# A change to a kernel

A Trainium2 kernel in raw Bass. Each change is traced through the code before it is run; then its result is given, and at the end why.

## The inputs

From the reference program:

~~~python
D_MODEL = 1024
BATCH = 1
SEQ = 512
DEPTH = 1
CHUNK = 64
EPS = 1e-6
D_RNN = 1024
RNN_BLOCKS = 8
RNN_BW = D_RNN // RNN_BLOCKS
CONV_W = 4
RG_C = 8.0
GLA_HEADS = 4
GLA_DK = 128
GLA_DV = 256
GLA_RANK = 16
GLA_TAU = 16.0
N_EXPERTS = 128
TOP_K = 8
D_EXPERT = 256
D_SHARED = 256
ROUTED_SCALE = 2.5
MOE_BLOCK = 64
IN_SPLITS = (D_RNN, D_RNN, GLA_HEADS * GLA_DK, GLA_HEADS * GLA_DK, GLA_HEADS * GLA_DV, GLA_HEADS * GLA_DV, GLA_RANK, D_MODEL, D_MODEL)
N_IN = 2 * D_RNN + 2 * GLA_HEADS * GLA_DK + 2 * GLA_HEADS * GLA_DV + GLA_RANK + 2 * D_MODEL
kernel_name = 'hybrid_rglru_gla_moe_adaln_encoder'
_drawn_inputs = setup_inputs
def setup_inputs(seed: int = 0) -> dict:
    key = jax.random.key(seed)
    ks = jax.random.split(key, 32)
    L, D = DEPTH, D_MODEL
    def nrm(k, shape, scale):
        return jax.random.normal(k, shape, jnp.float32) * scale
    def gain(k, shape):
        return 1.0 + 0.02 * jax.random.normal(k, shape, jnp.float32)
    a_pow = jax.random.uniform(ks[12], (L, D_RNN), jnp.float32, minval=0.9, maxval=0.999)
    a0 = a_pow ** (1.0 / RG_C)
    rg_lambda = jnp.log(a0) - jnp.log1p(-a0)
    return {
        'x': nrm(ks[0], (BATCH, SEQ, D), 1.0),
        'c': nrm(ks[1], (BATCH, D), 1.0),
        'ada_w': nrm(ks[2], (L, D, 6 * D), 0.5 * D ** -0.5),
        'ada_b': nrm(ks[3], (L, 6 * D), 0.02),
        'norm1_g': gain(ks[4], (L, D)),
        'w_in': nrm(ks[5], (L, D, N_IN), D ** -0.5),
        'conv_w': nrm(ks[6], (L, CONV_W, D_RNN), CONV_W ** -0.5),
        'conv_b': nrm(ks[7], (L, D_RNN), 0.02),
        'rg_wa': nrm(ks[8], (L, RNN_BLOCKS, RNN_BW, RNN_BW), RNN_BW ** -0.5),
        'rg_ba': nrm(ks[9], (L, D_RNN), 0.02),
        'rg_wx': nrm(ks[10], (L, RNN_BLOCKS, RNN_BW, RNN_BW), RNN_BW ** -0.5),
        'rg_bx': nrm(ks[11], (L, D_RNN), 0.02),
        'rg_lambda': rg_lambda,
        'gla_w_up': nrm(ks[13], (L, GLA_RANK, GLA_HEADS * GLA_DK), GLA_RANK ** -0.5),
        'gla_b_up': nrm(ks[14], (L, GLA_HEADS * GLA_DK), 0.02),
        'gla_norm_g': gain(ks[15], (L, GLA_HEADS, GLA_DV)),
        'w_branch_a': nrm(ks[16], (L, D_RNN, D), D_RNN ** -0.5),
        'w_branch_b': nrm(ks[17], (L, GLA_HEADS * GLA_DV, D), (GLA_HEADS * GLA_DV) ** -0.5),
        'w_out': nrm(ks[18], (L, D, D), D ** -0.5),
        'norm2_g': gain(ks[19], (L, D)),
        'router_w': nrm(ks[20], (L, D, N_EXPERTS), D ** -0.5),
        'router_b': nrm(ks[21], (L, N_EXPERTS), 0.01),
        'exp_w_gu': nrm(ks[22], (L, N_EXPERTS, D, 2 * D_EXPERT), D ** -0.5),
        'exp_w_down': nrm(ks[23], (L, N_EXPERTS, D_EXPERT, D), D_EXPERT ** -0.5),
        'shared_w_gu': nrm(ks[24], (L, D, 2 * D_SHARED), D ** -0.5),
        'shared_w_down': nrm(ks[25], (L, D_SHARED, D), D_SHARED ** -0.5),
        'final_g': gain(ks[26], (D,)),
    }
def setup_inputs(seed=0):
    import zlib
    import numpy as np
    out = dict(_drawn_inputs(seed))
    spreads = {}
    factors = {'norm1_g': 3.348,
     'rg_ba': 49.061,
     'rg_bx': 37.958,
     'gla_b_up': 7.915,
     'gla_norm_g': 22.325,
     'final_g': 7.63,
     'conv_b': 4.903,
     'norm2_g': 6.638,
     'router_b': 4.176}
    for name, (base, spread) in spreads.items():
        noise = np.random.default_rng([zlib.crc32(name.encode()), seed]).standard_normal(out[name].shape)
        drawn = base * np.exp(spread * noise) if base else spread * noise
        out[name] = __import__('jax').numpy.asarray(drawn.astype(out[name].dtype))
    for name, factor in factors.items():
        out[name] = (out[name] * factor).astype(out[name].dtype)
    return out
~~~

## The kernel

This version passes the check below. Parts that the changes do not touch are left out, as marked.

~~~python
from contextlib import ExitStack
import concourse.bass as bass
from concourse import mybir
ALU = mybir.AluOpType
ACT = mybir.ActivationFunctionType
F32 = mybir.dt.float32
F32R = mybir.dt.float32r
BF16 = mybir.dt.bfloat16
U32 = mybir.dt.uint32
AX_X = mybir.AxisListType.X
P = 128
T = 512
TT = T // P
D = 1024
KT = D // P
NC = 512
CHUNK = 64
NCHUNK = T // CHUNK
HEADS = 4
DK = 128
DV = 256
RANK = 16
RNN_BLOCKS = 8
CONV_W = 4
RG_C = 8.0
EPS = 1e-6
E = 128
# ... lines 28 to 36 stand in the diff
ADA_AFTER = {("ya", 0): (4, 5), ("ga", 1): (6, 7), ("ya", 1): (8, 9), ("out", 0): (10, 11)}
PIECES = 4
PK = KT // PIECES
SPLITS = 5
# ... lines 41 to 79 left out
def layer_program(nc, x, c, ada_w, ada_b, norm1_g, w_in, conv_w, conv_b, rg_wa, rg_ba, rg_wx, rg_bx,
# ... lines 81 to 86 left out
    with ExitStack() as ctx:
        def sb(name, shape, dt=F32, where=ctx):
            return where.enter_context(nc.sbuf_tensor(name, shape, dt))
        def sem(name):
            return ctx.enter_context(nc.semaphore(name))
        psum = ctx.enter_context(nc.psum_tensor("psum", [P, BANKS, NC], F32))
        u2_dram = nc.dram_tensor("u2_rows", (T, D), F32, kind="Internal").ap()
        sum_dram = nc.dram_tensor("expert_sum", (T + P, D), F32, kind="Internal").ap()
        x_tok = sb("x_tok", [P, TT, D])
        ident = sb("ident", [P, P])
# ... lines 97 to 99 left out
        iota_row = sb("iota_row", [P, P])
        block_start = sb("block_start", [P, TABLE])
# ... lines 102 to 104 left out
        stat = sb("stat", [P, 8])
        rstd = sb("rstd", [P, 8])
        mods = sb("mods", [P, 8, NC])
        g2_row = mods[:, 6:8, :].rearrange("p a b -> p (a b)")
        row_a = sb("row_a", [P, D])
        tmp_tok = sb("tmp_tok", [P, 2, D])
# ... lines 111 to 117 stand in the diff
        w_hi = sb("w_hi", [P, SPLITS, PK, NC], F32R, mix)
        w_lo = sb("w_lo", [P, SPLITS, PK, NC], F32R, mix)
        raw_part = ExitStack()
        oT = sb("oT", [P, KT, T], F32, raw_part)
        gate_w = sb("gate_w", [P, 2, RNN_BLOCKS, P], F32, raw_part)
        raw_part.close()
        o_hi = sb("o_hi", [P, KT, T], F32R, mix)
        o_lo = sb("o_lo", [P, KT, T], F32R, mix)
# ... lines 126 to 129 left out
        er = x_tok[:, 0:2].rearrange("p t (a n) -> p (t a) n", a=2)
        qT = x_tok[:, 2:4].rearrange("p t (a n) -> p (t a) n", a=2)
# ... lines 132 to 140 left out
        t1, t2 = tmp_tok[:, 1, 0:T], tmp_tok[:, 1, T:2 * T]
# ... lines 142 to 144 left out
        c_col = sb("c_col", [P, KT], F32, mix)
        decay = sb("decay", [P, HEADS, NCHUNK], F32, mix)
        later = sb("later", [P, P], F32, mix)
        in_chunk = sb("in_chunk", [P, 2], F32, mix)
# ... lines 149 to 177 stand in the diff
        expert_of = mods[0:1, 2, 0:TABLE].bitcast(U32)
        live_of = mods[0:1, 3, 0:TABLE].bitcast(U32)
        pick = scores[:, 0:2].bitcast(BF16).rearrange("p a (b n) -> p (a b) n", b=2)
# ... lines 181 to 199 stand in the diff
        act_emptied = sem("act_emptied")
        dve_emptied = sem("dve_emptied")
        act_own = sem("act_own")
# ... lines 203 to 209 left out
        piece_in = [sem(f"piece_in{p}") for p in range(PIECES)]
# ... lines 211 to 222 left out
        sums1, sums2, sums3 = [sem(f"sums{i}") for i in (1, 2, 3)]
# ... lines 224 to 243 left out
        nb_ready = sem("nb_ready")
        over_ready = sem("over_ready")
        tables_ready = sem("tables_ready")
# ... lines 247 to 267 stand in the diff
        scattered = sem("scattered")
        experts_done = sem("experts_done")
        found = sem("found")
        add_ready = sem("add_ready")
        step_done = sem("step_done")
        sum_started = sem("sum_started")
        h2_res = sem("h2_res")
        sum_in = sem("sum_in")
        out_ready = sem("out_ready")
        stored = sem("stored")
        def bank(name):
            return psum[:, J[name] % BANKS, :]
# ... lines 280 to 307 left out
        S = {name: n for n, name in enumerate(split_names)}
# ... lines 309 to 315 left out
        def split_hi(act, name):
            for p in range(PIECES):
                act.wait_ge(piece_in[p], 16 * (C[name] + 1))
                before = PIECES * S[name] + p - SPLITS
                if before >= 0:
                    m, q = divmod(before, PIECES)
                    if q < PIECES - 1:
                        act.wait_ge(split_used, (PIECES - 1) * m + q + 1)
                    else:
                        wait_job(act, last_job(split_names[m]))
                act.activation(w_hi[:, place_of(name, p)], raw(p), ACT.Copy).then_inc(hi_ready, 1)
        def split_lo(dve, name):
            for p in range(PIECES):
                at = place_of(name, p)
                dve.wait_ge(hi_ready, PIECES * S[name] + p + 1)
                dve.tensor_tensor(w_lo[:, at], raw(p), w_hi[:, at].bitcast(F32), ALU.subtract).then_inc(pieces_done, 1)
        sgu_w = ring[:, 0]
# ... lines 333 to 340 stand in the diff
        moe_bank = lambda n: psum[:, n, :]
        def live_blocks(eng, ask=True):
            with eng.Fori(0, SPANS) as span:
                live_span = eng.value_load(live_of[0:1, bass.ds(span * (SPAN * UNROLL), 1)], min_val=0, max_val=1)
                with eng.If(live_span > 0):
                    with eng.Fori(0, SPAN) as group:
                        i = span * SPAN + group
                        for s in range(UNROLL):
                            b = i * UNROLL + s
                            if not ask:
                                yield i, s, b
                                continue
                            live = eng.value_load(live_of[0:1, bass.ds(b, 1)], min_val=0, max_val=1)
                            with eng.If(live > 0):
                                yield i, s, b
                    eng.nop()
        block = ctx.enter_context(nc.Block())
        @block.sync
        def _(sp):
            for n, (name, src) in enumerate(chunks):
                for p in range(PIECES):
                    if n:
                        sp.wait_ge(pieces_done, PIECES * (n - 1) + p + 1)
                    sp.dma_start(raw(p), src[:, PK * p:PK * p + PK]).then_inc(piece_in[p], 16)
            sp.wait_ge(pieces_done, PIECES * len(chunks))
            sp.dma_start(sgu_w, k_major(shared_w_gu[0])).then_inc(shared_in[0], 16)
            sp.wait_ge(m_split, KT)
            sp.dma_start(sdown_w, shared_w_down[0].rearrange("(j p) n -> p j n", p=P)).then_inc(shared_in[1], 16)
# ... lines 369 to 403 stand in the diff
                sp.wait_ge(out_ready, t + 1)
                sp.dma_start(out[0].rearrange("(t p) d -> p t d", p=P)[:, t], x_tok[:, t]).then_inc(stored, 16)
            sp.wait_ge(stored, 16 * TT)
        @block.gpsimd
        def _(pool):
# ... lines 409 to 412 left out
            own(pool.memset(ident[:], 0.0))
# ... lines 414 to 425 left out
            own(pool.iota(iota_row[:], [[1, P]], base=0, channel_multiplier=0, allow_small_or_imprecise_dtypes=True))
            own(pool.iota(block_start[:], [[P, TABLE]], base=0, channel_multiplier=0, allow_small_or_imprecise_dtypes=True))
            own(pool.iota(dummy_row[:], [[0, 1]], base=T + 1, channel_multiplier=1, allow_small_or_imprecise_dtypes=True))
            own(pool.memset(later[CHUNK:P, 0:CHUNK], 0.0))
            pool.nop().then_inc(consts_ready, 1)
            wait_job(pool, ("out", 1, TT - 1))
            pool.memset(xg[:], 0.0).then_inc(xg_zero, 1)
            own(pool.iota(tok_cols[:, :, 0:1], [[0, TT], [0, 1]], base=1, channel_multiplier=1, allow_small_or_imprecise_dtypes=True))
            own(pool.iota(tok_cols[:, :, 1:2], [[P, TT], [0, 1]], base=0, channel_multiplier=0, allow_small_or_imprecise_dtypes=True))
            pool.nop().then_inc(xg_zero, 1)
            for t in range(2):
# ... lines 437 to 468 stand in the diff
            own = Own(act, act_own)
            act.dma_start(c_col[:], c.rearrange("o (k p) -> p (o k)", p=P), allow_slow_non_contiguous=True).then_inc(c_in, 16)
            act.dma_start(x_first, x_rows).then_inc(x_in, 16)
            act.dma_start(vec_rows[CW:CW + 32, :], conv_w[0].rearrange("j (k p) -> (j k) p", p=P)).then_inc(rows_in, 16)
            for at, v in ((CB, conv_b), (BA, rg_ba), (BX, rg_bx), (LAM, rg_lambda)):
                act.dma_start(vec_rows[at:at + 8, :], v.rearrange("o (k p) -> (o k) p", p=P)).then_inc(rows_in, 16)
            act.dma_start(vec_rows[GN:GN + 8, :], gla_norm_g[0].rearrange("h (k p) -> (h k) p", p=P)).then_inc(rows_in, 16)
            act.dma_start(row_a[:], norm1_g.broadcast_to([P, D])).then_inc(small_in, 16)
            act.dma_start(sh1sc1[:].rearrange("p a n -> p (a n)"), ada_b[:, 0:4 * NC].broadcast_to([P, 4 * NC])).then_inc(small_in, 16)
# ... lines 478 to 483 left out
            act.activation(c_col[:], c_col[:], ACT.Silu).then_inc(c_ready, 1)
            act.wait_ge(x_in, 16)
            for t in range(TT):
                if t:
                    act.wait_ge(sums1, t)
                act.activation(tmp_tok[:, 0], x_first[:, t], ACT.Square, accum_out=stat[:, t:t + 1]).then_inc(sums1, 1)
            act.wait_ge(sums1, TT)
            act.wait_ge(consts_ready, 1)
            act.activation(rstd[:, 0:TT], stat[:, 0:TT], ACT.Sqrt, bias=eps[:], scale=1.0 / D).then_inc(roots1, 1)
            act.wait_ge(small_in, 16 * SMALL)
            act.activation(wlr_hi[:], wlr[:], ACT.Copy).then_inc(lr_split, 1)
            for t in range(TT):
                for g in range(2):
                    wait_job(act, ("uT", t, g))
                    act.activation(uT_hi[:, 4 * g:4 * g + 4, t * P:(t + 1) * P], bank(("uT", t, g)).rearrange("p (k n) -> p k n", k=4), ACT.Copy).then_inc(u_hi, 1)
            split_hi(act, ("v", 0))
            wait_job(act, "lr")
            act.activation(lrT[0:RANK, :], bank("lr")[0:RANK, :], ACT.Copy).then_inc(act_emptied, 1)
# ... lines 502 to 588 left out
            for gate, y in (("gb", "yb"), ("ga", "ya")):
                for j in range(KT):
# ... lines 591 to 600 left out
                    if j == 3:
                        if gate == "ga":
                            act.wait_ge(hg_split, KT)
                            act.dma_start(mods[:].rearrange("p a n -> p (a n)"), ada_b[:, 4 * NC:12 * NC].broadcast_to([P, 8 * NC])).then_inc(mods_in, 16)
                        split_hi(act, (gate, 1))
                if gate == "gb":
                    split_hi(act, ("ga", 0))
                    wait_job(act, ("yb", KT - 1))
                    for j in range(KT):
                        act.wait_ge(gated, j + 1)
                        act.activation(o_hi[:, j], hgT[:, j], ACT.Copy).then_inc(hg_hi, 1)
            wait_job(act, ("ga", KT - 1))
            for j in range(KT):
# ... lines 614 to 616 left out
                act.activation(uT_hi[:, j], mT[:, j], ACT.Copy).then_inc(m_hi, 1)
            split_hi(act, ("out", 1))
            act.dma_start(row_a[:], norm2_g.broadcast_to([P, D])).then_inc(n2_in, 16)
            act.wait_ge(h_res, TT)
            wait_emptied(act, ("ada", 11))
            act.dma_start(router[:], k_major(router_w[0])).then_inc(router_in, 16)
# ... lines 623 to 629 stand in the diff
                act.wait_ge(u2_ready, t + 1)
                act.dma_start(u2_dram.rearrange("(t p) d -> p t d", p=P)[:, t], tmp_tok[:, t % 2]).then_inc(u2_out[t % 2], 16)
                for g in range(2):
                    wait_job(act, ("u2T", t, g))
                    act.activation(u2T[:, 4 * g:4 * g + 4, t * P:(t + 1) * P], bank(("u2T", t, g)).rearrange("p (k n) -> p k n", k=4), ACT.Copy).then_inc(act_emptied, 1)
            for t in range(TT):
                wait_job(act, ("router", t))
                act.activation(scores[:, t], bank(("router", t))[:, 0:E], ACT.Sigmoid).then_inc(act_emptied, 1)
            act.dma_start(row_a[:], final_g.rearrange("(o d) -> o d", o=1).broadcast_to([P, D])).then_inc(fg_in, 16)
            for t in range(TT):
# ... lines 640 to 642 left out
                act.activation(sgate, bank(("sgu", t))[:, 0:DE], ACT.Silu).then_inc(sgate_ready, 1)
            for t in range(TT):
                wait_job(act, ("shT", t))
                act.activation(shT[:, :, t * P:(t + 1) * P], bank(("shT", t))[:, 0:2 * P].rearrange("p (j n) -> p j n", j=2), ACT.Copy).then_inc(act_emptied, 1)
            for n in range(2):
                for t in range(TT):
                    wait_job(act, ("sdown", n, t))
# ... lines 650 to 687 stand in the diff
        def _(dve):
            own = Own(dve, dve_own)
            tt, ts, stt = dve.tensor_tensor, dve.tensor_scalar, dve.scalar_tensor_tensor
# ... lines 691 to 693 left out
            def ada_sum(i, acc):
# ... lines 695 to 697 left out
                for p in range(PIECES):
                    dve.wait_ge(piece_in[p], 16 * (c0 + 1))
                    if p:
                        dve.wait_ge(pieces_done, PIECES * c0 + p)
# ... lines 702 to 705 left out
                    stt(acc, raw(p)[:, 1], c_col[:, PK * p + 1:PK * p + 2], acc, ALU.mult, ALU.add).then_inc(pieces_done, 1)
            def ada_row(i, row):
                wait_job(dve, ("ada", i))
                tt(row, bank(("ada", i)), row, ALU.add).then_inc(dve_emptied, 1)
# ... lines 710 to 720 left out
            def u_lo(t):
                for g in range(2):
                    dve.wait_ge(u_hi, 2 * t + g + 1)
                    at = uT_lo[:, 4 * g:4 * g + 4, t * P:(t + 1) * P]
# ... lines 725 to 963 left out
            ts(sel[:, 0], bank("bstart_row")[:, 0:E], float(P), 1.0, ALU.mult, ALU.add).then_inc(dve_emptied, 1)
            wait_emptied(dve, "bstart_row")
            ts(over[:], block_start[:], n_col[:, 3:4], None, ALU.is_ge).then_inc(over_ready, 1)
# ... lines 967 to 979 left out
            ts(expert_row[:, 0:TABLE], bank("table")[0:1, 0:TABLE], float(E - 1), None, ALU.min).then_inc(dve_emptied, 1)
# ... lines 981 to 983 left out
            own(tt(fresh_row[:, 1:TABLE], expert_row[:, 1:TABLE], expert_row[:, 0:TABLE - 1], ALU.not_equal))
            own.settle()
            own(tt(fresh_row[:, 0:TABLE], fresh_row[:, 0:TABLE], live_row, ALU.mult))
            own.settle()
            own(dve.tensor_copy(fresh_of, fresh_row[:, 0:TABLE]))
            own.settle()
            own(dve.tensor_tensor_scan(live_row, fresh_row[:, 0:TABLE], fresh_row[:, 0:TABLE], -1.0, ALU.add, ALU.bypass))
            own.settle()
            own(dve.tensor_copy(order_of, live_row))
            dve.wait_ge(xg_zero, 2)
            own(dve.tensor_copy(pick_cols[:, :, 0:2], tok_cols[:]))
            own.settle()
            dve.nop().then_inc(tables_ready, 1)
            def pick_rows(n):
# ... lines 998 to 1007 stand in the diff
                dve.wait_ge(found, 4 * n + 1)
                stt(got[:, 5:6], got[:, 0:1], -1.0, got[:, 1:2], ALU.add, ALU.add).then_inc(found, 1)
                dve.wait_ge(found, 4 * n + 2)
                stt(got[:, 6:7], got[:, 5:6], 0.0, dummy_row[:], ALU.is_lt, ALU.mult).then_inc(found, 1)
# ... lines 1012 to 1052 stand in the diff
                own(own2)
                own.settle()
                tt(x_tok[:, t], x_tok[:, t], sum_tok[:, t], ALU.add).then_inc(h2_res, 1)
            dve.wait_ge(fg_in, 16)
            for t in range(TT):
# ... lines 1058 to 1060 left out
                stt(x_tok[:, t], x_tok[:, t], rstd[:, t:t + 1], row_a[:], ALU.mult, ALU.mult).then_inc(out_ready, 1)
        @block.tensor
        def _(pe):
# ... lines 1064 to 1069 left out
            def product(name, lhs, rhs, dst=None, tiles=KT):
                start_job(name)
                dst = bank(name) if dst is None else dst
                for k in range(tiles):
                    mm = pe.matmul(dst, lhs(k), rhs(k), start=(k == 0), stop=(k == tiles - 1))
                end_job(mm)
            def turn(name, src, tiles):
                start_job(name)
                for i, k in enumerate(tiles):
                    mm = pe.transpose(bank(name)[:, i * P:(i + 1) * P], src(k), ident[:])
                end_job(mm)
            def split_jobs(name, names, acts_hi, acts_lo, tokens_out):
                for j, job in enumerate(names):
                    start_job(job)
                    cols = slice(j * P, (j + 1) * P)
                    for k in range(KT):
# ... lines 1086 to 1088 left out
                        at = place_of(name, p)
                        for n, (w, acts) in enumerate(((w_hi, acts_hi), (w_hi, acts_lo), (w_lo, acts_hi))):
                            lhs, rhs = w[:, at, k % PK], acts[:, k]
                            lhs, rhs = (rhs[:, cols], lhs) if tokens_out else (lhs[:, cols], rhs)
                            mm = pe.matmul(bank(job), lhs, rhs, start=(k == 0 and n == 0), stop=(k == KT - 1 and n == 2))
# ... lines 1094 to 1117 left out
            for k in range(KT):
                for n, (w, acts) in enumerate(((wlr_hi, uT_hi), (wlr_hi, uT_lo), (wlr_lo, uT_hi))):
                    mm = pe.matmul(bank("lr")[0:RANK, :], w[:, k], acts[:, k], start=(k == 0 and n == 0), stop=(k == KT - 1 and n == 2))
# ... lines 1121 to 1130 left out
            for h in range(HEADS):
                for t in range(TT):
                    at = h * NCHUNK + 2 * t
                    mm = pe.matmul(bank("tot")[:, at:at + 2], la[:, t, h * DK:(h + 1) * DK], in_chunk[:], start=True, stop=True)
# ... lines 1135 to 1137 left out
            for n in range(NCHUNK + 1):
                if n < NCHUNK:
                    t, lo = n // 2, (n % 2) * CHUNK
                    wait_emptied(pe, ("k", t))
                    for g in range(2):
                        start_job(("kv", n, g))
                        for h in range(2 * g, 2 * g + 2):
                            mm = pe.matmul(bank(("kv", n, g))[:, (h % 2) * DV:(h % 2 + 1) * DV], er[lo:lo + CHUNK, t, h * DK:(h + 1) * DK],
                                           v_tok[lo:lo + CHUNK, t, h * DV:(h + 1) * DV], start=True, stop=True)
                        end_job(mm)
                if n >= 1:
# ... lines 1149 to 1152 left out
                    for j in range(KT):
                        mm = pe.matmul(bank(("o", m))[:, j * CHUNK:(j + 1) * CHUNK], state[:, m % 2, j // 2, (j % 2) * P:(j % 2 + 1) * P],
# ... lines 1155 to 1198 left out
            for t in range(TT):
                for i in range(t + 1):
                    mm = pe.matmul(bank("pos")[:, t * E:(t + 1) * E], tri[:] if i == t else ones_b[:], mask_b[:, i], start=(i == 0), stop=(i == t))
            end_job(mm)
            pe.wait_ge(nb_ready, 1)
            product("bstart_col", lambda k: tri[:], lambda k: nb_rep[:, 0:1], dst=bank("bstart_col")[:, 0:1], tiles=1)
            product("bstart_row", lambda k: nb_rep[:], lambda k: tri[:], dst=bank("bstart_row")[:, 0:E], tiles=1)
            pe.wait_ge(over_ready, 1)
            product("table", lambda k: ones_b[:, 0:1], lambda k: over[:], dst=bank("table")[0:1, 0:TABLE], tiles=1)
# ... lines 1208 to 1210 left out
            pe.wait_ge(shared_in[1], 16)
            wait_emptied(pe, ("shT", TT - 1))
            for n in range(2):
# ... lines 1214 to 1264 stand in the diff
def kernel(**inputs):
    import numpy as _np
    import concourse.bacc as _bacc
    from concourse import mybir as _mybir
# ... lines 1269 to 1275 left out
    result = nc.dram_tensor("result", (1, T, D), _mybir.dt.float32, kind="ExternalOutput").ap()
# ... lines 1277 to 1279 left out
~~~

## The check

Each version is built for the chip and then run in the instruction-level simulator with its race detector on. The run must end, and the outputs must be finite and agree with the reference within bounds. A version can fail by a data race, a semaphore race, a deadlock, NaN or inf, wrong values, a read of memory that it has not written, or a refusal by the build. The simulator fills memory that was never written with NaN and refuses most reads of bytes that still belong to an earlier tile.

## Change 1, to the kernel above

~~~diff
--- before.py
+++ after.py
@@ -28,9 +28,11 @@
 TOP_K = 8
 DE = 256
 MOE_BLOCKS = (T * TOP_K - E) // P + E
-UNROLL, SPAN = 3, 6
+UNROLL, SPAN = 4, 4
 SPANS = -(-MOE_BLOCKS // (UNROLL * SPAN))
-TABLE = SPANS * SPAN * UNROLL + UNROLL
+AHEAD = 3
+TABLE = SPANS * SPAN * UNROLL + 2 * UNROLL
+HALVES = 3
 ROUTED_SCALE = 2.5
 BANKS = 8
 W_RX, W_RG, W_Q, W_K, W_V, W_OG, W_LR, W_GA, W_GB = 0, 1024, 2048, 2560, 3072, 4096, 5120, 5136, 6160
@@ -111,7 +113,11 @@
         ring_place = ExitStack()
         ring = sb("ring", [P, 2, KT, NC], F32, ring_place)
         ring_place.close()
-        gu_hi = sb("gu_hi", [P, 2, KT, 2 * DE], F32R)
+        ew_place = ExitStack()
+        ew_hi = sb("ew_hi", [P, 2, 2 * HALVES, D], F32R, ew_place)
+        ew_place.close()
+        mix_floor = ExitStack()
+        sb("mix_floor", [P, 2 * KT, NC], F32, mix_floor)
         mix = ExitStack()
         uT_hi = sb("uT_hi", [P, KT, T], F32R, mix)
         uT_lo = sb("uT_lo", [P, KT, T], F32R, mix)
@@ -149,29 +155,33 @@
         state = tmp_tok[:, :, :].rearrange("p s (h v) -> p s h v", h=HEADS)
         CW, CB, BA, BX, LAM, GN = 0, 32, 40, 48, 56, 64
         mix.close()
+        mix_floor.close()
         moe = ExitStack()
-        gu_lo = sb("gu_lo", [P, 2, KT, 2 * DE], F32R, moe)
-        gu_raw = sb("gu_raw", [P, KT, 2 * DE], F32, moe)
-        w_dn = sb("w_dn", [P, UNROLL, 2, D], F32, moe)
+        sb("under_ew_hi", [P, 2, 2 * HALVES, D], F32, moe)
+        ew_lo = sb("ew_lo", [P, 2, 2 * HALVES, D], F32R, moe)
+        ew_raw = sb("ew_raw", [P, 2 * HALVES, D], F32, moe)
         rows_place = ExitStack()
         u2T = sb("u2T", [P, KT, T], F32, rows_place)
         rows_place.close()
-        xT_hi = sb("xT_hi", [P, KT, P], F32R, moe)
-        xT_lo = sb("xT_lo", [P, KT, P], F32R, moe)
-        over_rest = sb("over_rest", [P, KT, P * 2], F32, moe)
-        xg = sb("xg", [P, UNROLL, D], F32, moe)
-        xT = sb("xT", [P, KT, P], F32, moe)
-        y_rows = sb("y_rows", [P, D], F32, moe)
-        router = sb("router", [P, KT, E], F32, moe)
+        xT_hi = sb("xT_hi", [P, 2, KT, P], F32R, moe)
+        xT_lo = sb("xT_lo", [P, 2, KT, P], F32R, moe)
+        xg = sb("xg", [P, 2, D], F32, moe)
+        y_rows = tmp_tok
+        w_left = ew_raw[:, 3, 0:TT * E].rearrange("p (t e) -> p t e", t=TT)
+        router = ew_raw[:, 4].rearrange("p (k e) -> p k e", k=KT)
+        square = ew_raw[:, 5]
         bias_row = sb("bias_row", [P, E], F32, moe)
         scores = sb("scores", [P, TT, E], F32, moe)
         sel = sb("sel", [P, TT, E], F32, moe)
         slot = sb("slot", [P, TT, E], F32, moe)
+        hT_place = ExitStack()
+        hT_hi = sb("hT_hi", [P, 2, P], F32R, hT_place)
+        hT_lo = sb("hT_lo", [P, 2, P], F32R, hT_place)
+        hT_place.close()
         mask = sb("mask", [P, TT, E], F32, moe)
         mask_b = sb("mask_b", [P, TT, E], BF16, moe)
         top8 = sb("top8", [P, TT, TOP_K], F32, moe)
         w3 = sb("w3", [P, TT, E, 3], BF16, moe)
-        w_left = sb("w_left", [P, TT, E], F32, moe)
         n_col = sb("n_col", [P, 8], F32, moe)
         nb_rep = sb("nb_rep", [P, P], BF16, moe)
         over = sb("over", [P, TABLE], BF16, moe)
@@ -181,19 +191,19 @@
         pick_cols = sb("pick_cols", [P, TT, 5], BF16, moe)
         tok_cols = sb("tok_cols", [P, TT, 2], F32, moe)
         got = sb("got", [P, 8], F32, moe)
+        rel = sb("rel", [P, TT, 1], F32, moe)
         row_idx = sb("row_idx", [P, UNROLL, 1], U32, moe)
         order_of = mods[0:1, 4, 0:TABLE].bitcast(U32)
         fresh_of = mods[0:1, 5, 0:TABLE].bitcast(U32)
-        add_idx = sb("add_idx", [P, UNROLL, 1], U32, moe)
+        add_idx = sb("add_idx", [P, 2, 1], U32, moe)
         live_count = sb("live_count", [1, 1], U32, moe)
         row_w = sb("row_w", [P, UNROLL], F32, moe)
         gate_h = sel[:, 0:2].rearrange("p a n -> p (a n)")
         h_tok = sel[:, 2:4].rearrange("p a n -> p (a n)")
-        hT = mask[:, 0:2]
-        live_row = xT[0:1, 0:2].rearrange("p a n -> p (a n)")[:, 0:TABLE]
-        expert_row = xT[0:1, 2:4].rearrange("p a n -> p (a n)")
-        fresh_row = xT[0:1, 4:6].rearrange("p a n -> p (a n)")
-        sgate = xT[:, 0:2].rearrange("p a n -> p (a n)")
+        live_row = square[0:1, 0:TABLE]
+        expert_row = square[0:1, 256:512]
+        fresh_row = square[0:1, 512:768]
+        sgate = square[:, 0:DE]
         sum_tok = u2T[:, :, :].rearrange("p (t a) n -> p t (a n)", a=2)
         moe.close()
         job_done = sem("job_done")
@@ -247,21 +257,22 @@
         sgate_ready = sem("sgate_ready")
         sh_ready = sem("sh_ready")
         xg_zero = sem("xg_zero")
-        w_loaded = [sem(f"w_loaded{s}") for s in range(UNROLL)]
+        rel_ready = sem("rel_ready")
         pick_ready = sem("pick_ready")
         idx_psum = sem("idx_psum")
         idx_ready = sem("idx_ready")
-        gathered = [sem(f"gathered{s}") for s in range(UNROLL)]
+        gathered = [sem(f"gathered{s}") for s in range(2)]
         xT_psum = sem("xT_psum")
         xT_ready = sem("xT_ready")
         xT_hi_ready = sem("xT_hi_ready")
-        gu_in = [sem(f"gu_in{p}") for p in range(PIECES)]
-        gu_hi_ready = sem("gu_hi_ready")
-        gu_split = sem("gu_split")
+        ew_in = [sem(f"ew_in{p}") for p in range(HALVES)]
+        ew_hi_ready = sem("ew_hi_ready")
+        ew_split = sem("ew_split")
         gu_done = sem("gu_done")
         silu_done = sem("silu_done")
         h_ready = sem("h_ready")
         hT_psum = sem("hT_psum")
+        hT_hi_ready = sem("hT_hi_ready")
         hT_ready = sem("hT_ready")
         y_psum = sem("y_psum")
         y_ready = sem("y_ready")
@@ -333,8 +344,19 @@
         sdown_w = ring[:, 1, 0:4].rearrange("p (j a) n -> p j (a n)", j=2)
         sh_tok = ring[:, 1, 4:6].rearrange("p a (t n) -> p (a t) n", n=DE)
         shT = ring[:, 1, 6:8]
-        expert_gu = exp_w_gu[0].rearrange("e (p k) f -> e p k f", k=KT)
-        expert_dn = exp_w_down[0].rearrange("e (j p) n -> e p j n", p=P)
+        expert_gu = exp_w_gu[0].rearrange("e (p k) f -> e p (k f)", k=KT)
+        expert_dn = exp_w_down[0].rearrange("e (p j) n -> e p (j n)", j=2)
+        def ew_source(e, p):
+            one = expert_gu[bass.ds(e, 1), :, 2 * D * p:2 * D * p + 2 * D] if p < 2 else expert_dn[bass.ds(e, 1)]
+            return one.rearrange("o p n -> p (o n)")
+        def ew_place_of(w, order, p):
+            return w[:, bass.ds(order % 2, 1), 2 * p:2 * p + 2].rearrange("p o c n -> p (o c n)")
+        def ew_raw_of(p):
+            return ew_raw[:, 2 * p:2 * p + 2].rearrange("p c n -> p (c n)")
+        def gu_of(w, order, k):
+            return w[:, bass.ds(order % 2, 1), k // 2, k % 2 * NC:k % 2 * NC + NC].rearrange("p o n -> p (o n)")
+        def dn_of(w, order, j, g):
+            return w[:, bass.ds(order % 2, 1), 4 + j, g * NC:g * NC + NC].rearrange("p o n -> p (o n)")
         x_rows = x[0].rearrange("(t p) d -> p t d", p=P)
         SMALL = 5
         GU, HT, IDX, Y0 = 2, 3, 4, 5
@@ -369,35 +391,14 @@
             wait_job(sp, ("out", 1, TT - 1))
             wait_emptied(sp, ("out", 1, TT - 1))
             sp.wait_ge(tables_ready, 1)
-            def load_down(b, s, done=None):
-                live = sp.value_load(live_of[0:1, bass.ds(b, 1)], min_val=0, max_val=1)
-                with sp.If(live > 0):
-                    e = sp.value_load(expert_of[0:1, bass.ds(b, 1)], min_val=0, max_val=E - 1)
-                    fresh = sp.value_load(fresh_of[0:1, bass.ds(b, 1)], min_val=0, max_val=1)
-                    order = sp.value_load(order_of[0:1, bass.ds(b, 1)], min_val=0, max_val=E)
-                    place = order % UNROLL
-                    if done is not None:
-                        sp.wait_ge(y_psum, done)
-                    sp.dma_start(w_dn[:, bass.ds(place, 1)].rearrange("p o j n -> p (o j) n"), expert_dn[bass.ds(e, 1)].rearrange("o p j n -> p (o j) n"),
-                                 cond=fresh > 0, bounds_check="skip_entire_dma").then_inc(w_loaded[s], 16)
-            def load_gu(b, first=False):
+            for i, s, b in live_blocks(sp, ask=False):
                 fresh = sp.value_load(fresh_of[0:1, bass.ds(b, 1)], min_val=0, max_val=1)
                 with sp.If(fresh > 0):
                     e = sp.value_load(expert_of[0:1, bass.ds(b, 1)], min_val=0, max_val=E - 1)
                     order = sp.value_load(order_of[0:1, bass.ds(b, 1)], min_val=0, max_val=E)
-                    for p in range(PIECES):
-                        if not first:
-                            sp.wait_ge(gu_split, order * PIECES + p + 1)
-                        sp.dma_start(gu_raw[:, PK * p:PK * p + PK], expert_gu[bass.ds(e, 1), :, PK * p:PK * p + PK].rearrange("o p k f -> p (o k) f")).then_inc(gu_in[p], 16)
-            load_gu(0, first=True)
-            load_down(0, 0)
-            load_gu(1)
-            load_down(1, 1)
-            load_gu(2)
-            load_down(2, 2)
-            for i, s, b in live_blocks(sp, ask=False):
-                load_gu(b + UNROLL)
-                load_down(b + UNROLL, s, 2 * b + 4)
+                    for p in range(HALVES):
+                        sp.wait_ge(ew_split, order * HALVES + p + 1)
+                        sp.dma_start(ew_raw_of(p), ew_source(e, p)).then_inc(ew_in[p], 16)
             sp.wait_ge(experts_done, 1)
             sp.dma_start(sum_tok, sum_dram[0:T].rearrange("(t p) d -> p t d", p=P)).then_inc(sum_in, 16)
             for t in range(TT):
@@ -437,32 +438,35 @@
                 pool.wait_ge(u2_out[t % 2], 32)
             pool.wait_ge(sum_started, 16)
             pool.wait_ge(xg_zero, 1)
-            pool.dma_start(sum_dram[T:T + P], xg[:, 0]).then_inc(scattered, 16)
-            pool.wait_ge(scattered, 16)
+            for s in range(2):
+                pool.dma_start(sum_dram[T:T + P], xg[:, 0]).then_inc(scattered, 16)
+                pool.wait_ge(scattered, 16 * s + 16)
             pool.wait_ge(tables_ready, 1)
             def step(n):
                 if not isinstance(n, int) or n > 0:
                     pool.wait_ge(step_done, n)
                 pool.tensor_tensor(step_word[:], ones[0:1, 0:1], ones[0:1, 0:1], ALU.mult).then_inc(step_done, 1)
-            def gather(b, s, n):
-                pool.wait_ge(idx_ready, b + 1)
-                step(n)
-                pool.indirect_dma_start(xg[:, s], None, u2_dram, bass.IndirectOffsetOnAxis(row_idx[:, s], 0),
-                                        bounds_check=T - 1, oob_is_err=False).then_inc(gathered[s], 16)
+            def gather(n, s, at):
+                pool.wait_ge(idx_ready, n + 1)
+                step(at)
+                pool.indirect_dma_start(xg[:, s % 2], None, u2_dram, bass.IndirectOffsetOnAxis(row_idx[:, s], 0),
+                                        bounds_check=T - 1, oob_is_err=False).then_inc(gathered[s % 2], 16)
             gather(0, 0, 0)
             gather(1, 1, 1)
+            pool.wait_ge(xT_psum, 1)
+            gather(2, 2, 2)
             for i, s, b in live_blocks(pool):
-                pool.wait_ge(xT_psum, 2 * b + 2)
-                gather(b + 2, (s + 2) % UNROLL, 2 * b + 2)
-                pool.wait_ge(scattered, 16 * b + 16)
-                pool.wait_ge(y_ready, 2 * b + 4)
+                pool.wait_ge(xT_psum, b + 2)
+                gather(b + AHEAD, (s + AHEAD) % UNROLL, 2 * b + 3)
+                pool.wait_ge(scattered, 16 * b + 32)
+                pool.wait_ge(y_ready, b + 2)
                 pool.wait_ge(add_ready, b + 1)
-                step(2 * b + 3)
-                pool.indirect_dma_start(sum_dram, bass.IndirectOffsetOnAxis(add_idx[:, s], 0), y_rows[:], None,
+                step(2 * b + 4)
+                pool.indirect_dma_start(sum_dram, bass.IndirectOffsetOnAxis(add_idx[:, s % 2], 0), y_rows[:, s % 2], None,
                                         compute_op=ALU.add, bounds_check=T + P - 1, oob_is_err=True).then_inc(scattered, 16)
             live_n = pool.value_load(live_count[0:1, 0:1], min_val=1, max_val=MOE_BLOCKS)
-            pool.wait_ge(scattered, 16 * live_n + 16)
-            pool.wait_ge(step_done, 2 * live_n + 2)
+            pool.wait_ge(scattered, 16 * live_n + 32)
+            pool.wait_ge(step_done, 2 * live_n + 3)
             pool.tensor_tensor(step_word[:], ones[0:1, 0:1], ones[0:1, 0:1], ALU.mult).then_inc(experts_done, 1)
         @block.scalar
         def _(act):
@@ -623,7 +627,7 @@
             act.dma_start(bias_row[:], router_b.broadcast_to([P, E])).then_inc(router_in, 16)
             for t in range(TT):
                 act.wait_ge(h_res, TT + t + 1)
-                act.activation(xT[:].rearrange("p k n -> p (k n)"), x_tok[:, t], ACT.Square, accum_out=stat[:, 4 + t:5 + t]).then_inc(sums2, 1)
+                act.activation(square, x_tok[:, t], ACT.Square, accum_out=stat[:, 4 + t:5 + t]).then_inc(sums2, 1)
                 act.wait_ge(sums2, t + 1)
                 act.activation(rstd[:, 4 + t:5 + t], stat[:, 4 + t:5 + t], ACT.Sqrt, bias=eps[:], scale=1.0 / D).then_inc(roots2, 1)
             for t in range(TT):
@@ -650,38 +654,46 @@
                     act.activation(sum_tok[:, t, n * NC:(n + 1) * NC], bank(("sdown", n, t)), ACT.Copy).then_inc(act_emptied, 1)
             wait_emptied(act, ("sdown", 1, TT - 1))
             act.dma_start(sum_dram[0:T].rearrange("(t p) d -> p t d", p=P), sum_tok).then_inc(sum_started, 16)
-            def turned_rows(n):
-                for g in range(2):
-                    act.wait_ge(xT_psum, 2 * n + 1 + g)
-                    act.activation(xT_hi[:, 4 * g:4 * g + 4], moe_bank(g).rearrange("p (k n) -> p k n", k=4), ACT.Copy).then_inc(xT_hi_ready, 1)
-            def expert_hi(n):
+            def rows_hi(n, s):
+                act.wait_ge(xT_psum, n + 1)
+                act.activation(xT_hi[:, s % 2].rearrange("p k n -> p (k n)"), psum[:, 0:2, :].rearrange("p g n -> p (g n)"), ACT.Copy).then_inc(xT_hi_ready, 1)
+            def expert_hi(n, pieces):
                 fresh = act.value_load(fresh_of[0:1, bass.ds(n, 1)], min_val=0, max_val=1)
                 with act.If(fresh > 0):
                     order = act.value_load(order_of[0:1, bass.ds(n, 1)], min_val=0, max_val=E)
-                    for p in range(PIECES):
-                        act.wait_ge(gu_in[p], order * 16 + 16)
-                        act.activation(gu_hi[:, bass.ds(order % 2, 1), PK * p:PK * p + PK].rearrange("p o k f -> p (o k) f"),
-                                       gu_raw[:, PK * p:PK * p + PK], ACT.Copy).then_inc(gu_hi_ready, 1)
+                    for p in pieces:
+                        act.wait_ge(ew_in[p], order * 16 + 16)
+                        act.activation(ew_place_of(ew_hi, order, p), ew_raw_of(p), ACT.Copy).then_inc(ew_hi_ready, 1)
+            def silu(n):
+                act.wait_ge(gu_done, n + 1)
+                if not isinstance(n, int) or n:
+                    act.wait_ge(h_ready, n)
+                act.activation(gate_h, moe_bank(GU)[:, 0:DE], ACT.Silu).then_inc(silu_done, 1)
             act.wait_ge(tables_ready, 1)
             act.wait_ge(sum_started, 16)
-            expert_hi(0)
-            expert_hi(1)
-            turned_rows(0)
-            act.nop().then_inc(y_ready, 2)
+            act.nop().then_inc(y_ready, 1)
+            expert_hi(0, (0, 1))
+            rows_hi(0, 0)
+            rows_hi(1, 1)
+            expert_hi(0, (2,))
+            expert_hi(1, (0,))
+            silu(0)
+            expert_hi(1, (1,))
             for i, s, b in live_blocks(act):
-                act.wait_ge(gu_done, b + 1)
-                act.wait_ge(h_ready, b + 1)
-                act.activation(gate_h, moe_bank(GU)[:, 0:DE], ACT.Silu).then_inc(silu_done, 1)
-                turned_rows(b + 1)
-                expert_hi(b + 2)
+                act.wait_ge(hT_psum, b + 1)
+                act.activation(hT_hi[:].rearrange("p j n -> p (j n)"), moe_bank(HT)[:, 0:2 * P], ACT.Copy).then_inc(hT_hi_ready, 1)
+                rows_hi(b + 2, s)
+                expert_hi(b + 1, (2,))
+                expert_hi(b + 2, (0,))
+                silu(b + 1)
+                expert_hi(b + 2, (1,))
                 act.wait_ge(idx_ready, b + 1)
                 act.wait_ge(scattered, 16 * b + 16)
-                for g in range(2):
-                    act.wait_ge(y_psum, 2 * b + 3 + g)
-                    act.activation(y_rows[:, g * NC:(g + 1) * NC], moe_bank(Y0 + g), ACT.Copy, scale=row_w[:, s:s + 1]).then_inc(y_ready, 1)
+                act.wait_ge(y_psum, b + 1)
+                act.activation(y_rows[:, s % 2], psum[:, Y0:Y0 + 2, :].rearrange("p g n -> p (g n)"), ACT.Copy, scale=row_w[:, s:s + 1]).then_inc(y_ready, 1)
             for t in range(TT):
                 act.wait_ge(h2_res, t + 1)
-                act.activation(xT[:].rearrange("p k n -> p (k n)"), x_tok[:, t], ACT.Square, accum_out=stat[:, t:t + 1]).then_inc(sums3, 1)
+                act.activation(square, x_tok[:, t], ACT.Square, accum_out=stat[:, t:t + 1]).then_inc(sums3, 1)
                 act.wait_ge(sums3, t + 1)
                 act.activation(rstd[:, t:t + 1], stat[:, t:t + 1], ACT.Sqrt, bias=eps[:], scale=1.0 / D).then_inc(roots3, 1)
         @block.vector
@@ -998,10 +1010,10 @@
                 e = dve.value_load(expert_of[0:1, bass.ds(n, 1)], min_val=0, max_val=E - 1)
                 if not isinstance(n, int) or n:
                     dve.wait_ge(idx_psum, n)
-                for t in range(TT):
-                    own_loop = ts(pick[:, t], iota_row[:], block_start[:, bass.ds(n, 1)], slot[:, t, bass.ds(e, 1)], ALU.add, ALU.is_equal)
-                    own_loop.then_inc(pick_ready, 1)
+                ts(rel[:], slot[:, :, bass.ds(e, 1)], block_start[:, bass.ds(n, 1)], None, ALU.subtract).then_inc(rel_ready, 1)
                 dve.tensor_copy(pick_cols[:, :, 2:5], w3[:, :, bass.ds(e, 1), :].rearrange("p t o w -> p t (o w)")).then_inc(pick_ready, 1)
+                dve.wait_ge(rel_ready, n + 1)
+                tt(pick, iota_row[:].unsqueeze(1).broadcast_to([P, TT, P]), rel[:].broadcast_to([P, TT, P]), ALU.is_equal).then_inc(pick_ready, 1)
             def find_rows(n, s):
                 dve.wait_ge(idx_psum, n + 1)
                 dve.tensor_copy(got[:, 0:5], moe_bank(IDX)[:, 0:5]).then_inc(found, 1)
@@ -1012,41 +1024,47 @@
                 stt(row_w[:, s:s + 1], got[:, 2:3], got[:, 3:4], got[:, 4:5], ALU.add, ALU.add).then_inc(found, 1)
                 dve.wait_ge(found, 4 * n + 4)
                 tt(row_idx[:, s], got[:, 5:6], got[:, 6:7], ALU.add).then_inc(idx_ready, 1)
-            def rows_lo(n):
-                for g in range(2):
-                    dve.wait_ge(xT_hi_ready, 2 * n + 1 + g)
-                    tt(xT_lo[:, 4 * g:4 * g + 4], moe_bank(g).rearrange("p (k n) -> p k n", k=4), xT_hi[:, 4 * g:4 * g + 4].bitcast(F32), ALU.subtract).then_inc(xT_ready, 1)
-            def expert_lo(n):
+            def rows_lo(n, s):
+                dve.wait_ge(xT_hi_ready, n + 1)
+                tt(xT_lo[:, s % 2].rearrange("p k n -> p (k n)"), psum[:, 0:2, :].rearrange("p g n -> p (g n)"),
+                   xT_hi[:, s % 2].rearrange("p k n -> p (k n)").bitcast(F32), ALU.subtract).then_inc(xT_ready, 1)
+            def expert_lo(n, pieces):
                 fresh = dve.value_load(fresh_of[0:1, bass.ds(n, 1)], min_val=0, max_val=1)
                 with dve.If(fresh > 0):
                     order = dve.value_load(order_of[0:1, bass.ds(n, 1)], min_val=0, max_val=E)
-                    for p in range(PIECES):
-                        dve.wait_ge(gu_hi_ready, order * PIECES + p + 1)
-                        at = (slice(None), bass.ds(order % 2, 1), slice(PK * p, PK * p + PK))
-                        tt(gu_lo[at].rearrange("p o k f -> p (o k) f"), gu_raw[:, PK * p:PK * p + PK],
-                           gu_hi[at].rearrange("p o k f -> p (o k) f").bitcast(F32), ALU.subtract).then_inc(gu_split, 1)
-            dve.nop().then_inc(h_ready, 1)
-            dve.nop().then_inc(gu_split, PIECES)
-            for n in range(2):
+                    for p in pieces:
+                        dve.wait_ge(ew_hi_ready, order * HALVES + p + 1)
+                        tt(ew_place_of(ew_lo, order, p), ew_raw_of(p), ew_place_of(ew_hi, order, p).bitcast(F32), ALU.subtract).then_inc(ew_split, 1)
+            def gated_up(n):
+                dve.wait_ge(silu_done, n + 1)
+                if not isinstance(n, int) or n:
+                    dve.wait_ge(hT_psum, n)
+                tt(h_tok, gate_h, moe_bank(GU)[:, DE:2 * DE], ALU.mult).then_inc(h_ready, 1)
+            dve.nop().then_inc(ew_split, HALVES)
+            for n in range(AHEAD):
                 pick_rows(n)
                 find_rows(n, n)
-            pick_rows(2)
-            expert_lo(0)
-            expert_lo(1)
-            rows_lo(0)
+            pick_rows(AHEAD)
+            expert_lo(0, (0, 1))
+            rows_lo(0, 0)
+            rows_lo(1, 1)
+            expert_lo(0, (2,))
+            expert_lo(1, (0,))
+            gated_up(0)
+            expert_lo(1, (1,))
             for i, s, b in live_blocks(dve):
-                dve.wait_ge(silu_done, b + 1)
-                dve.wait_ge(hT_psum, b + 1)
-                tt(h_tok, gate_h, moe_bank(GU)[:, DE:2 * DE], ALU.mult).then_inc(h_ready, 1)
-                dve.wait_ge(hT_psum, b + 2)
-                dve.wait_ge(y_psum, 2 * b + 2)
-                dve.tensor_copy(hT, moe_bank(HT)[:, 0:2 * P].rearrange("p (j n) -> p j n", j=2)).then_inc(hT_ready, 1)
-                rows_lo(b + 1)
-                dve.wait_ge(y_ready, 2 * b + 2)
-                dve.tensor_copy(add_idx[:, s], row_idx[:, s]).then_inc(add_ready, 1)
-                find_rows(b + 2, (s + 2) % UNROLL)
-                expert_lo(b + 2)
-                pick_rows(b + 3)
+                dve.wait_ge(hT_hi_ready, b + 1)
+                tt(hT_lo[:].rearrange("p j n -> p (j n)"), moe_bank(HT)[:, 0:2 * P], hT_hi[:].rearrange("p j n -> p (j n)").bitcast(F32), ALU.subtract).then_inc(hT_ready, 1)
+                dve.wait_ge(y_ready, b + 1)
+                find_rows(b + AHEAD, (s + AHEAD) % UNROLL)
+                dve.wait_ge(scattered, 16 * b + 16)
+                dve.tensor_copy(add_idx[:, s % 2], row_idx[:, s]).then_inc(add_ready, 1)
+                rows_lo(b + 2, s)
+                pick_rows(b + AHEAD + 1)
+                expert_lo(b + 1, (2,))
+                expert_lo(b + 2, (0,))
+                gated_up(b + 1)
+                expert_lo(b + 2, (1,))
             dve.wait_ge(sum_in, 16)
             for t in range(TT):
                 own2 = tt(sum_tok[:, t], sum_tok[:, t], g2_row, ALU.mult)
@@ -1214,51 +1232,55 @@
                 for t in range(TT):
                     product(("sdown", n, t), lambda k: shT[:, k, t * P:(t + 1) * P], lambda k: sdown_w[:, k, n * NC:(n + 1) * NC], tiles=2)
             def find(n):
-                pe.wait_ge(pick_ready, 5 * n + 5)
+                pe.wait_ge(pick_ready, 2 * n + 2)
                 if not isinstance(n, int) or n:
                     pe.wait_ge(idx_ready, n)
                 for t in range(TT):
                     mm = pe.matmul(moe_bank(IDX)[:, 0:5], pick[:, t], pick_cols[:, t], start=(t == 0), stop=(t == TT - 1))
                 mm.then_inc(idx_psum, 1)
-            def turn_rows(n, s, uses, tiles=range(KT)):
-                pe.wait_ge(gathered[s], uses)
-                for k in tiles:
-                    mm = pe.transpose(moe_bank(k // 4)[:, (k % 4) * P:(k % 4 + 1) * P], xg[:, s, bass.ds(k, P, KT)], ident[:])
-                    if k % 4 == 3:
-                        mm.then_inc(xT_psum, 1)
+            def turn_rows(n, s, uses):
+                pe.wait_ge(gathered[s % 2], uses)
+                if not isinstance(n, int) or n:
+                    pe.wait_ge(xT_ready, n)
+                for k in range(KT):
+                    mm = pe.transpose(moe_bank(k // 4)[:, (k % 4) * P:(k % 4 + 1) * P], xg[:, s % 2, bass.ds(k, P, KT)], ident[:])
+                mm.then_inc(xT_psum, 1)
+            def gate_up(n, s, order):
+                pe.wait_ge(xT_ready, n + 1)
+                pe.wait_ge(ew_split, order * HALVES + HALVES + 2)
+                for k in range(KT):
+                    for m, (w, rows) in enumerate(((ew_hi, xT_hi), (ew_lo, xT_hi), (ew_hi, xT_lo))):
+                        mm = pe.matmul(moe_bank(GU), rows[:, s % 2, k], gu_of(w, order, k),
+                                       start=(k == 0 and m == 0), stop=(k == KT - 1 and m == 2))
+                mm.then_inc(gu_done, 1)
             pe.wait_ge(act_emptied, emptied_by.count("act"))
             pe.wait_ge(dve_emptied, emptied_by.count("dve"))
             pe.wait_ge(tables_ready, 1)
-            pe.nop().then_inc(hT_psum, 1)
-            pe.nop().then_inc(y_psum, 2)
-            find(0)
-            find(1)
+            for n in range(AHEAD):
+                find(n)
             turn_rows(0, 0, 16)
+            turn_rows(1, 1, 16)
+            first = pe.value_load(order_of[0:1, 0:1], min_val=0, max_val=E)
+            gate_up(0, 0, first)
             for i, s, b in live_blocks(pe):
                 order = pe.value_load(order_of[0:1, bass.ds(b, 1)], min_val=0, max_val=E)
-                place, gu_place = bass.ds(order % UNROLL, 1), bass.ds(order % 2, 1)
-                pe.wait_ge(xT_ready, 2 * b + 2)
-                pe.wait_ge(gu_split, order * PIECES + 2 * PIECES)
-                for k in range(KT):
-                    for n, (w, rows) in enumerate(((gu_hi, xT_hi), (gu_lo, xT_hi), (gu_hi, xT_lo))):
-                        mm = pe.matmul(moe_bank(GU), rows[:, k], w[:, gu_place, k].rearrange("p o n -> p (o n)"),
-                                       start=(k == 0 and n == 0), stop=(k == KT - 1 and n == 2))
-                mm.then_inc(gu_done, 1)
-                after = (s + 1) % UNROLL, 16 * i + 16 + 16 * ((s + 1) // UNROLL)
-                turn_rows(b + 1, *after, tiles=range(6))
-                pe.wait_ge(h_ready, b + 2)
+                after = pe.value_load(order_of[0:1, bass.ds(b + 1, 1)], min_val=0, max_val=E)
+                pe.wait_ge(h_ready, b + 1)
                 for j in range(2):
-                    mm = pe.transpose(moe_bank(HT)[:, j * P:(j + 1) * P], h_tok[:, j * P:(j + 1) * P], ident[:])
+                    mm = pe.transpose(moe_bank(HT)[:, j * P:(j + 1) * P], h_tok[:, bass.ds(j, P, 2)], ident[:])
                 mm.then_inc(hT_psum, 1)
-                turn_rows(b + 1, *after, tiles=range(6, KT))
-                find(b + 2)
+                find(b + AHEAD)
+                turn_rows(b + 2, s, 16 * (2 * i + (s + 2) // 2) + 16)
+                gate_up(b + 1, s + 1, after)
                 pe.wait_ge(hT_ready, b + 1)
-                pe.wait_ge(w_loaded[s], 16 * i + 16)
-                pe.wait_ge(y_ready, 2 * b + 2)
+                pe.wait_ge(ew_split, order * HALVES + 2 * HALVES)
+                pe.wait_ge(y_ready, b + 1)
                 for g in range(2):
                     for j in range(2):
-                        mm = pe.matmul(moe_bank(Y0 + g), hT[:, j], w_dn[:, place, j, g * NC:(g + 1) * NC].rearrange("p o n -> p (o n)"), start=(j == 0), stop=(j == 1))
-                    mm.then_inc(y_psum, 1)
+                        for m, (w, rows) in enumerate(((ew_hi, hT_hi), (ew_lo, hT_hi), (ew_hi, hT_lo))):
+                            mm = pe.matmul(moe_bank(Y0 + g), rows[:, j], dn_of(w, order, j, g),
+                                           start=(j == 0 and m == 0), stop=(j == 1 and m == 2))
+                mm.then_inc(y_psum, 1)
 _INS = ["x", "c", "ada_w", "ada_b", "norm1_g", "w_in", "conv_w", "conv_b", "rg_wa", "rg_ba", "rg_wx", "rg_bx",
         "rg_lambda", "gla_w_up", "gla_b_up", "gla_norm_g", "w_branch_a", "w_branch_b", "w_out", "norm2_g",
         "router_w", "router_b", "exp_w_gu", "exp_w_down", "shared_w_gu", "shared_w_down", "final_g"]
~~~

### Trace

1. Hunks in order.
- Constants: UNROLL 4, SPAN 4, AHEAD 3, HALVES 3, TABLE recomputed.
- SBUF: ew_hi under ring and mix; mix_floor; ew_lo, ew_raw; xT_hi and xT_lo doubled; xg has 2 slots; y_rows = tmp_tok; w_left, router and square sit in ew_raw; hT_hi/hT_lo sit under mask; rel is new; add_idx has 2 slots; row tables and sgate move to square.
- Semaphores: rel_ready, ew_in, ew_hi_ready, ew_split, hT_hi_ready; gathered becomes two.
- Views ew_source, ew_place_of, ew_raw_of, gu_of, dn_of.
- SP loads three pieces per fresh expert. Pool gathers three ahead.
- ACT, DVE and PE loops are reordered; the down product is split into three terms.

2. Table bounds. MOE_BLOCKS = 31 + 128 = 159, SPANS = ceil(159/16) = 10, TABLE = 160 + 8 = 168. The farthest index is `pick_rows(b + AHEAD + 1)`: 158 + 4 = 162. It fits. live_row needs 168 of the 256 elements before expert_row.

3. Layout, in KiB from ring's start B. ew_hi 0-48; mix starts at 32: uT_hi 32-48, uT_lo 48-64, w_hi 64-84, w_lo 84-104, o_hi 104-120, o_lo 120-136. In moe: ew_lo 48-96, ew_raw 96-120, then u2T 120-136 over xT_hi 120-128 and xT_lo 128-136, xg 136-144. bias_row stays at 144 as before, and later tiles do not grow. Space holds. w_left (108-112), router (112-116) and square (116-120) lie in old w_lo/o_hi space, dead once h_res has reached TT. What the omitted mix tiles hold at 136-144 when xg is cleared is not printed; the clear waits for `("out", 1, TT - 1)`.

4. May SP overwrite router, w_left, square or sgate too early? SP waits `tables_ready`. The DVE code after that increment is all printed, and no shared-expert work is in it, so DVE's use of sgate comes earlier. Router products feed the tables, and DVE's uses of w_left come earlier too. Closed.

5. Weight pipeline. The nop gives ew_split 3. Piece p of order o waits 3o+p+1, exactly when piece p of order o-1 is split. DVE's order is (0:0,1), (0:2), (1:0), (1:1), then in trip 0 (1:2), (2:0), (2:1): ascending. `gate_up(0)` waits 5, which is 3 + 2 pieces. The down product waits 3o+6, all three. Overwrite of slot o%2: pieces 0 and 1 of block b+2 follow ACT's `hT_psum, b + 1`, so gate_up(b) is over; piece 2 of b+1 follows the previous trip's `y_psum` b, so down(b-1) is over. DVE follows through ew_hi_ready. Each ew_in has one DMA in flight.

6. Gathers. Block n uses gathered[n%2], count 16(n//2)+16; PE's `16 * (2 * i + (s + 2) // 2) + 16` gives 32 at b=0, 32 at b=1 and 48 at b=2, matching n=2,3,4. gather(b+3) waits xT_psum b+2, so turn_rows(b+1), the same slot, is complete. Step counts: 3 at start, 2b+3 and 2b+4 inside, 2L+3 at the end for L live blocks. Consistent.

7. Scatter. Two zero stores give 32; scatter b waits 16b+32, so scatters are serial. add_idx[s%2] and y_rows[s%2] wait 16b+16, which is scatter b-2. row_idx slot (b+3)%4 belonged to b-1, whose gather and row_w read precede y_ready b+1. tmp_tok's u2_out stores finish before the first zero store, which ACT's `scattered` wait of 16 covers.

8. PSUM. Banks 0-1: turn_rows(n) waits xT_ready n. GU: gate_up(b+1) follows h_ready b+1, set after both silu and DVE reads. HT: the next transposes follow PE's hT_ready b+1. IDX: find(n) waits idx_ready n. Y0/Y0+1: y_ready b+1. ACT reads two adjacent banks; the Trainium skill (advanced details page) allows one instruction over several banks on trn2.

9. Values. Gate/up piece layout puts k at row k//2, half k%2, and feature 8p+k matches `bass.ds(k, P, KT)`. Down "(p j)" matches `h_tok[:, bass.ds(j, P, 2)]`. rel compares slot minus block_start to iota: the same test, in small integers. rel waits rel_ready n+1 before its read.

10. Deadlock. Trip b: PE needs h_ready b+1 (previous trip), gather(b+2) (Pool trip b-1), xT_ready b+2 (DVE trip b-1). DVE's gated_up(b+1) needs silu(b+1), whose gate_up needs nothing later from DVE. SP's piece for b+2 needs splits from trip b-1 or earlier in DVE's order. No cycle. After the last live block, order stays at the last expert, so gate_up(L) passes.

11. The end. SP's `sp.dma_start(sum_tok, ...)` after `experts_done` writes u2T at 120-136, which covers both xT_hi and xT_lo. Are the run-ahead uses of these closed? Take b = L-1. PE's gate_up(L) precedes y_psum L on PE, and TensorE matmuls complete in order. ACT's rows_hi(L+1) precedes its y_ready L+1. Pool's scatter waits both through `y_ready, b + 2`.

12. DVE: rows_lo(L+1) writes `xT_lo[:, s % 2]` with xT_ready L+2. It now stands after `dve.tensor_copy(add_idx...).then_inc(add_ready, 1)`. Pool waits add_ready L and idx_ready L+3, both incremented earlier. PE's largest xT_ready wait is L+1, from turn_rows(L+1) and gate_up(L): rows_lo(L) only. ACT's silu(L) waits h_ready L, from DVE's previous trip. hT_ready L precedes rows_lo too. The last ew_split belongs to live experts, and order(L-1)'s piece 2 is split in trip L-2 at latest. So no wait on the way to experts_done covers rows_lo(L+1).

13. Could the removed order have supplied it? Yes: the old loop ran `rows_lo(b + 1)` before add_idx, so add_ready carried it to Pool and SP. DVE's own `sum_in` wait orders only its later reads. A DVE write to xT_lo and a DMA write to the same bytes (sum_tok for t = 2, 3) are thus unordered. In time the scatter usually leaves DVE a wide margin, so values would likely be right; only an ordering check sees it.

14. Forecast: the weight, gather, bank and count changes close. The fault met is the unordered write of rows_lo(L+1) against the sum_in load, present on every run as a missing edge, though rarely overlapping in time. A data race report is expected; if the detector judges only actual overlap, the version would pass.

Verdict before the run: it fails with a data race (chance of passing: 42 in 100).

### Result

The version failed with a data race.

~~~text
RaceCondition: Single-core race (core 0)
WRITE(u2T) without proper synchronization with prior op READ(xT_hi) which is DVE instruction #1553, but this WRITE is only synchronized with DVE instructions through #1552. The current op is SDMA packets on HWDGE queue of SP (qSPDynamicHW) engines 0,1,2,3,4,5,6,7,8,9,10,11,12,13,14,15 (#289 on engine 0).
Prior Instruction I-4444 : DVE TensorTensor wait:S[xT_hi_ready]>=R[DVE_tmp_4418] out=[dt.float32r@xT_lo_set+1024:[[2048, 128], [1, 1024]]] in=[dt.float32@psum_set:[[4096, 128], [1, 1024]], dt.float32@xT_hi_set+1024:[[2048, 128], [1, 1024]]] op=AluOpType.subtract  update:S[xT_ready]++1
Current Instruction I-654 :  SP DMACopy wait:S[experts_done]>=1 out=[dt.float32@u2T_set:[[4096, 128], [1024, 4], [1, 1024]]] in=[dt.float32@expert_sum_set:[[1024, 128], [131072, 4], [1, 1024]]] queue=qSPDynamicHW mode=Copy oob_is_err=True cce_op=AluOpType.bypass single_packet=False ant_dge_precooked=True  update:S[sum_in]+=16
~~~

## Trying a fix

Step 12 found this fault. Instruction #1553 is `rows_lo(b + 2, s)` of the last trip, writing `xT_lo` from `xT_hi`. Reaching DVE only through #1552, the `add_ready` copy, `experts_done` leaves it unordered before SP's #289 write of `u2T`. Restoring `rows_lo` before `add_ready` supplies the order.

~~~diff
--- before.py
+++ after.py
@@ -1058,7 +1058,7 @@
                 dve.wait_ge(y_ready, b + 1)
                 find_rows(b + AHEAD, (s + AHEAD) % UNROLL)
+                rows_lo(b + 2, s)
                 dve.wait_ge(scattered, 16 * b + 16)
                 dve.tensor_copy(add_idx[:, s % 2], row_idx[:, s]).then_inc(add_ready, 1)
-                rows_lo(b + 2, s)
                 pick_rows(b + AHEAD + 1)
                 expert_lo(b + 1, (2,))
~~~

Pool's wait for `add_ready` now carries the last `rows_lo` through `experts_done` to SP, covering both its `xT_hi` read and `xT_lo` write. No count or space changes. The new risk is a cycle, but `rows_lo(b + 2)` needs PE's turn in trip b, fed by Pool's gather from trip b-1, ahead of that trip's scatter. Later DVE run-ahead work stays outside `u2T`. A second fault hidden by the first is the main remaining risk. Chance of passing: 87 in 100.

The patched version passed the check.

The run confirms the order that `add_ready` restores and the absence of a cycle in the checked case; the patched version was not run on a chip. The patch cures the fault. It gives up part of the change's new order: `add_idx` again waits for `rows_lo`, and so for PE's turn of block b+2. The scatter already followed that turn through `y_ready, b + 2`; it now waits for `rows_lo` as well. Another place is SP's load, which could wait for the last `xT_ready` after reading `live_count`.

## Why change 1 failed

As in the race message, a DMA's write needs a synchronisation edge, direct or through a chain of waits, to another engine's earlier access of its bytes. Before the change `rows_lo(b + 1)` stood ahead of the `add_ready` increment.

The edge is missing on a chip too. The reported read yields only unused rows, but the same instruction's write could corrupt `sum_tok` for t = 3, under slot 1 (t = 2 when the last slot is 0). Actual harm is unclear and not run.

The trace in hindsight. The forecast before the first run was right. Step 12 decided it, and step 13 found the protection in the old order. The trace named the `xT_lo` write; the message names the same instruction's `xT_hi` read.

Step 3 has slips. "later tiles do not grow" is false: `row_idx` and `row_w` go from 3 to 4, `TABLE` from 165 to 168 and `rel` is new, though the removed `w_left` tile frees 2048 bytes. "w_left (108-112)" is 108-110 KiB. "old w_lo/o_hi space" is `o_hi`'s and not `w_lo`'s, since `w_lo` ends at 104. What lay at 136-144 rested on left-out lines; the patched version's pass shows no conflict there.

The result settles step 14's doubt: the checker reports a missing edge.

Step 4's "is all printed" is false: DVE's final loop, behind its `sum_in` and `fg_in` waits, has left-out lines. They come after `experts_done`, so the step's conclusion about SP's early loads stands.

Step 10's "from trip b-1 or earlier" holds for pieces 0 and 1 only: piece 2 of a fresh b+2 can wait for piece 2 of b+1, split in trip b. It is used only in trip b+1, so no cycle follows.

To carry over. When a loop that works ahead is reordered, list every run-ahead instruction that an engine issues after its last increment on the way to the code behind the loop. Check that a later write to the bytes such an instruction reads or writes, or a later read of the bytes it writes, is ordered after it, directly or through a chain of waits.
